# A change to a kernel

A Trainium2 kernel in raw Bass. Each change is traced through the code before it is run; then its result is given, and at the end why.

## The inputs

From the reference program:

~~~python
D_MODEL = 1024
BATCH = 1
SEQ = 4096
DEPTH = 1
D_MIX = D_MODEL
D_POOL = D_MIX // 2
D_MLSTM = D_MIX - D_POOL
POOL_WINDOWS = (2, 4, 8, 16)
N_POOL_GROUPS = len(POOL_WINDOWS)
POOL_GROUP_DIM = D_POOL // N_POOL_GROUPS
N_HEADS = 4
HEAD_DIM = D_MLSTM // N_HEADS
CONV_WIDTH = 4
CHUNK = 128
EPS = 1e-6
OFF_U = 0
OFF_ZP = OFF_U + D_POOL
OFF_Q = OFF_ZP + D_POOL
OFF_K = OFF_Q + D_MLSTM
OFF_V = OFF_K + D_MLSTM
OFF_O = OFF_V + D_MLSTM
OFF_ZM = OFF_O + D_MLSTM
OFF_G = OFF_ZM + D_MLSTM
D_IN_PROJ = OFF_G + 2 * N_HEADS
kernel_name = "hymba_pool_mlstm_adaln_block"
_drawn_inputs = setup_inputs
def setup_inputs(seed: int = 0) -> dict:
    key = jax.random.key(seed)
    ks = jax.random.split(key, 16)
    nrm = jax.random.normal
    f32 = jnp.float32
    x = nrm(ks[0], (BATCH, SEQ, D_MODEL), f32)
    c = nrm(ks[1], (BATCH, D_MODEL), f32)
    norm_g = 1.0 + 0.02 * nrm(ks[2], (DEPTH, D_MODEL), f32)
    w_ada = 0.5 * D_MODEL ** -0.5 * nrm(ks[3], (DEPTH, D_MODEL, 3 * D_MODEL), f32)
    b_ada = 0.01 * nrm(ks[4], (DEPTH, 3 * D_MODEL), f32)
    w_in = D_MODEL ** -0.5 * nrm(ks[5], (DEPTH, D_MODEL, D_IN_PROJ), f32)
    b_igate = 0.1 * nrm(ks[6], (DEPTH, N_HEADS), f32)
    b_fgate = jnp.linspace(3.0, 6.0, N_HEADS, dtype=f32)[None, :] + 0.1 * nrm(ks[7], (DEPTH, N_HEADS), f32)
    b_gates = jnp.concatenate([b_igate, b_fgate], axis=-1)
    conv_w = 0.5 * nrm(ks[8], (DEPTH, CONV_WIDTH, 2 * D_MLSTM), f32)
    conv_b = 0.02 * nrm(ks[9], (DEPTH, 2 * D_MLSTM), f32)
    w_pool = POOL_GROUP_DIM ** -0.5 * nrm(ks[10], (DEPTH, N_POOL_GROUPS, POOL_GROUP_DIM, POOL_GROUP_DIM), f32)
    ls_pool = 1.0 + 0.1 * nrm(ks[11], (DEPTH, D_POOL), f32)
    mh_norm_g = 1.0 + 0.02 * nrm(ks[12], (DEPTH, D_MLSTM), f32)
    w_out = D_MIX ** -0.5 * nrm(ks[13], (DEPTH, D_MIX, D_MODEL), f32)
    final_g = 1.0 + 0.02 * nrm(ks[14], (D_MODEL,), f32)
    return {"x": x, "c": c, "norm_g": norm_g, "w_ada": w_ada, "b_ada": b_ada,
            "w_in": w_in, "b_gates": b_gates, "conv_w": conv_w, "conv_b": conv_b,
            "w_pool": w_pool, "ls_pool": ls_pool, "mh_norm_g": mh_norm_g,
            "w_out": w_out, "final_g": final_g}
def setup_inputs(seed=0):
    import zlib
    import numpy as np
    out = dict(_drawn_inputs(seed))
    spreads = {}
    factors = {'norm_g': 8.0,
     'b_ada': 8.0,
     'conv_b': 64.0,
     'ls_pool': 3.945,
     'mh_norm_g': 64.0,
     'final_g': 8.827,
     'conv_w': 3.968}
    for name, (base, spread) in spreads.items():
        noise = np.random.default_rng([zlib.crc32(name.encode()), seed]).standard_normal(out[name].shape)
        drawn = base * np.exp(spread * noise) if base else spread * noise
        out[name] = __import__('jax').numpy.asarray(drawn.astype(out[name].dtype))
    for name, factor in factors.items():
        out[name] = (out[name] * factor).astype(out[name].dtype)
    return out
~~~

## The kernel

This version passes the check below. Parts that the changes do not touch are left out, as marked.

~~~python
from contextlib import ExitStack
import numpy as np
import concourse.bass as bass
from concourse import mybir
F32 = mybir.dt.float32
F32R = mybir.dt.float32r
BF16 = mybir.dt.bfloat16
ALU = mybir.AluOpType
ACT = mybir.ActivationFunctionType
AX = mybir.AxisListType
P = 128
D = 1024
KT = D // P
SEQ = 4096
BLK = 512
NB = SEQ // BLK
NC = BLK // P
NH = 4
CW = 4
WINDOWS = (2, 4, 8, 16)
EPS = 1e-6
OFF_U, OFF_ZP, OFF_Q, OFF_K, OFF_V, OFF_O, OFF_ZM, OFF_G = (512 * i for i in range(8))
# ... lines 23 to 27 left out
V_UNITS = KT
# ... lines 29 to 39 left out
V_LO = SLOT // 2
PREPS = 8
# ... lines 42 to 44 left out
K_ID, K_TRI, K_BIG, K_END = 0, 128, 256, 384
K_COR = 15 * NH
TASK = {}
# ... lines 48 to 77 left out
def build(nc, x, c, norm_g, w_ada, b_ada, w_in, b_gates, conv_w, conv_b, w_pool, ls_pool, mh_norm_g,
# ... lines 79 to 82 left out
    with ExitStack() as ctx:
        def sb(name, shape, dt=F32):
            return ctx.enter_context(nc.sbuf_tensor("sb_" + name, shape, dt))
        def bank(name):
            return ctx.enter_context(nc.psum_tensor("ps_" + name, [P, 512], F32))
        def sem(name):
            return ctx.enter_context(nc.semaphore(name))
        hT_hi, hT_lo = sb("hT_hi", [P, KT, BLK], F32R), sb("hT_lo", [P, KT, BLK], F32R)
# ... lines 91 to 100 left out
        mixp_hi = nc.alloc_sbuf_tensor_at("sb_mixp_hi", [P, NH, BLK], F32R, offset=mixp_at)
        mixp_lo = nc.alloc_sbuf_tensor_at("sb_mixp_lo", [P, NH, BLK], F32R, offset=mixp_at + NH * BLK * 4)
        mixm_hi, mixm_lo = sb("mixm_hi", [P, 2, NH, P], F32R), sb("mixm_lo", [P, 2, NH, P], F32R)
        qT, kT, oz = sb("qT", [P, NH, BLK]), sb("kT", [P, NH, BLK]), sb("oz", [P, NH, BLK])
        v = sb("v", [P, NC, NH, P + 1])
        shifted = sb("shifted", [P, 2, HALO + BLK])
        acc_cv = sb("acc_cv", [P, HALO + BLK])
# ... lines 108 to 115 stand in the diff
        x_in = sb("x_in", [P, 2, D])
        x_res = sb("x_res", [P, 2, D])
        full = [dmat, k_w]
        normed = qT[:, :, :].rearrange("p (a h) n -> p a (h n)", a=2)
        junk = tanh[:, :].bitcast(BF16)
        fg = sb("fg", [P, D])
        wpool = q_in
        cst = sb("cst", [P, K_END])
        warm = sb("warm", [P, NH, 15])
# ... lines 125 to 137 stand in the diff
        m_prev, m_last = sb("m_prev", [P, 20]), sb("m_last", [P, 16])
        mp_col = sb("mp_col", [16, 1])
        m_row = sb("m_row", [P, P])
# ... lines 141 to 149 stand in the diff
        sco = bank("sco")
        bro = bank("bro")
        num = [bank("num0"), bank("num1")]
        kv = [bank("kv0"), bank("kv1")]
# ... lines 154 to 159 stand in the diff
        ident, tri, bigm = cst[:, K_ID:K_ID + P], cst[:, K_TRI:K_TRI + P], cst[:, K_BIG:K_BIG + P]
        cst_loaded, par_loaded, misc_loaded = sem("cst_loaded"), sem("par_loaded"), sem("misc_loaded")
        rows_zeroed, mhalf_ready = sem("rows_zeroed"), sem("mhalf_ready")
        fg_loaded = sem("fg_loaded")
        ada_loaded, gate_loaded = [sem(f"ada_loaded{g}") for g in range(8)], [sem(f"gate_loaded{k}") for k in range(KT)]
# ... lines 165 to 167 left out
        wout_loaded = [sem(f"wout_loaded{k}") for k in range(KT)]
# ... lines 169 to 172 left out
        w_kept_done = [sem(f"w_kept_done{i}") for i in range(RING)]
        par_T, par_ready, c_tanh, silu_c_ready = sem("par_T"), sem("par_ready"), sem("c_tanh"), sem("silu_c_ready")
# ... lines 175 to 180 stand in the diff
        a_ready, diag_ready, m_ready = sem("a_ready"), sem("diag_ready"), sem("m_ready")
        inter_row_ready, expo_ready, expo_done = sem("inter_row_ready"), sem("expo_ready"), sem("expo_done")
# ... lines 183 to 190 left out
        bro_full, bro_free = sem("bro_full"), sem("bro_free")
# ... lines 192 to 198 left out
        num_done, kv_done, h_ready, c_done = sem("num_done"), sem("kv_done"), sem("h_ready"), sem("c_done")
# ... lines 200 to 210 left out
        def reach(eng, sem, value):
            if not (isinstance(value, int) and value <= 0):
                eng.wait_ge(sem, value)
        def unit_used(eng, b, m):
# ... lines 215 to 218 left out
            else:
                t, half = divmod(m - V_UNITS, 2)
# ... lines 221 to 228 left out
        def halves(m):
            if m % UNITS < V_UNITS:
                return slice(0, WV), slice(V_LO, V_LO + WV)
            return slice(0, 512), slice(512, 1024)
        def both(t, m):
            n, width = (V_LO, WV) if m % UNITS < V_UNITS else (512, 512)
# ... lines 235 to 240 stand in the diff
        def _(sp):
            def slot_free(b, m):
                if before(m) is not None:
                    unit_used(sp, b, before(m))
                elif slot(m) >= LOW:
                    reach(sp, acc_full, b * TASKS)
            def kept_wait(m):
                sp.wait_ge(w_kept_done[slot(m)], 16 * kept_count(m))
            def load_raw(m, b=0):
# ... lines 250 to 252 left out
                if m < V_UNITS:
                    src, dst = w_in_v[:, m, OFF_V:OFF_V + 512], w_raw[:, slot(m), V_LO:V_LO + 512]
                    sp.dma_start(w_raw[:, slot(m), V_LO + 512:V_LO + WV],
                                 w_in_v[:, m, OFF_G:OFF_G + 8]).then_inc(wg_loaded[m], 16)
                else:
                    name, i = TILES[(m - V_UNITS) // 2]
                    half = (m - V_UNITS) % 2
                    off = OFFSET[name] + P * i
                    src = w_in_v[:, 4 * half:4 * half + 4, off:off + P]
                    dst = w_raw[:, slot(m), 512:1024].rearrange("p (k n) -> p k n", n=P)
                sp.dma_start(dst, src).then_inc(w_loaded[slot(m)], 16)
            def keep_w(m, b=0):
                sp.wait_ge(w_lo_done, split_no(b, m) + 1)
                sp.dma_start(both(w_kept[m], m), both(w_split[:, slot(m), :], m).bitcast(F32)).then_inc(w_kept_done[slot(m)], 16)
            def load_w(b, m):
                slot_free(b, m)
                n = m % UNITS
                sp.dma_start(both(w_split[:, slot(n), :], m).bitcast(F32), both(w_kept[n], m)).then_inc(w_loaded[slot(n)], 16)
            def load_fold(f):
# ... lines 272 to 285 stand in the diff
            def store(b, j):
                sp.wait_ge(o_ready, b * NC + (j + 1))
                sp.dma_start(out[0, bass.ds(b * BLK + j * P, P), :], normed[:, j % 2, :]).then_inc(stored[j % 2], 16)
            sp.dma_start(cst[:, :], consts[:, 0:K_END]).then_inc(cst_loaded, 16)
            rows = hm[:, 0, :]
            sp.wait_ge(rows_zeroed, 1)
            for at, src in ((C_NG, norm_g[0].rearrange("(t p) -> t p", p=P)), (C_C, c[0].rearrange("(t p) -> t p", p=P)),
# ... lines 293 to 297 left out
                sp.dma_start(rows[at:at + src.shape[0], :], src).then_inc(par_loaded, 16)
            def load_ada(g):
                half, pair = g % 2, g // 2
                off = D * half + 256 * pair
                sp.dma_start(ada_raw[:, g, :, :], w_ada_v[:, :, off:off + 256]).then_inc(ada_loaded[g], 16)
            def load_gate(k):
                sp.wait_ge(ada_used, k // 2 + 1)
                sp.dma_start(gate_raw[:, k, :], w_ada_v[:, k, 2 * D:3 * D]).then_inc(gate_loaded[k], 16)
# ... lines 306 to 317 stand in the diff
            load_ada(3)
            load_raw(2)
# ... lines 320 to 403 left out
            for i in range(2):
                sp.wait_ge(stored[i], 16 * 2 * NB)
        @block.tensor
        def _(pe):
            def split3(dst, st_hi, st_lo, mv_hi, mv_lo, start, stop):
# ... lines 409 to 424 stand in the diff
            def ada(s):
                for g in (2 * s, 2 * s + 1):
                    pe.wait_ge(ada_loaded[g], 16)
                    for t in range(2):
                        at = 8 * (s // 2) + 4 * (g % 2) + 2 * (s % 2) + t
                        dst = acc[1][:, at:at + 1]
                        for k in range(ADA_SUMMED, KT):
                            pe.matmul(dst, ada_raw[:, g, k, chunk(t)], silu_c[:, k:k + 1], start=k == ADA_SUMMED, stop=False)
# ... lines 433 to 436 left out
            def turn_first(i):
# ... lines 438 to 443 left out
                c, half = i % NC, i // NC
# ... lines 445 to 447 left out
            def gate_broadcast():
                pe.wait_ge(gate_summed, 1)
                pe.wait_ge(v_copied_act, 1)
                for n in range(KT):
                    dst = kv[n // 4][:, chunk(n % 4)]
# ... lines 453 to 457 left out
            def one_block(b, last_block, first=False, second=False):
# ... lines 459 to 467 left out
                def tile(name, i):
                    dst = acc_wait(name, i)
# ... lines 470 to 546 left out
                for t, (name, i) in enumerate(TILES[:16]):
# ... lines 548 to 550 left out
                    if t == 0:
                        bro_wait(1)
                        pe.wait_ge(lf_ready, b + 1)
                        pe.matmul(bro[:, 0:16], tri, lf[:, :], start=True, stop=True)
                        pe.matmul(bro[:, 16:32], col(ones, 0), lf[:, :], start=True, stop=True).then_inc(bro_full, 1)
# ... lines 556 to 562 stand in the diff
                        pe.matmul(bro[:, 0:16], col(ones, 0), diag[:, :], start=True, stop=True).then_inc(bro_full, 1)
                    if t == 6:
                        bro_wait(4)
                        pe.wait_ge(m_ready, b + 1)
                        pe.transpose(bro[:, chunk(0)], m_row[:, :], ident).then_inc(bro_full, 1)
# ... lines 568 to 587 left out
                def numerator_and_update(j):
# ... lines 589 to 593 left out
                    for h in range(NH):
                        dst = num[h // 2][:, 129 * (h % 2):129 * (h % 2) + 129]
# ... lines 596 to 603 left out
                def hm_transposed(j):
                    bro_wait(5 + j)
                    pe.wait_ge(hm_ready, b * NC + (j + 1))
                    for h in range(NH):
                        last = pe.transpose(bro[:, chunk(h)], hm[:, h, :], ident)
                    last.then_inc(bro_full, 1)
                for j in range(NC):
# ... lines 611 to 613 left out
                    tile("zp", j)
# ... lines 615 to 620 stand in the diff
                    if first and i == 0:
                        pe.wait_ge(wout_lo_done, KT)
                    if i % 2 == 0:
                        pe.wait_ge(m_lo, b * NC + (j + 1))
                    for h in range(NH):
                        split3(dst[:, :], mixm_hi[:, j % 2, h, :], mixm_lo[:, j % 2, h, :],
                               wo_hi[:, NH + h, cols], wo_lo[:, NH + h, cols], h == 0, False)
                def out_p(i):
                    j, cols = i // 2, slice(512 * (i % 2), 512 * (i % 2) + 512)
                    dst = acc[TASK["out", i] % 2]
                    if i == 0:
                        pe.wait_ge(y_lo, b * NH + NH)
                    for g in range(NH):
# ... lines 634 to 657 stand in the diff
            one_block(NB - 1, True)
        @block.scalar
        def _(act):
            def split_w(m, b=0):
# ... lines 662 to 664 left out
                if m < V_UNITS:
# ... lines 666 to 679 stand in the diff
            def scale_first(c):
                act.wait_ge(x_rs_done, c + 1)
                src = (x_in, x_res)[c // 2][:, c % 2, :]
                act.activation(src, src, ACT.Copy, scale=x_rs[:, c % 2:c % 2 + 1]).then_inc(x_scaled, 1)
            def hi_first(i):
                c, half = i % NC, i // NC
                act.wait_ge(h_full, i + 1)
                act.activation(hT_hi[:, 4 * half:4 * half + 4, chunk(c)], full[i % 2][:, :, :], ACT.Copy).then_inc(h_hi, 1)
# ... lines 688 to 694 stand in the diff
                split_w(m)
            for i in range(PREPS):
# ... lines 697 to 699 left out
            def wout_high(k):
                act.wait_ge(wout_scaled, k + 1)
                act.activation(wo_hi[:, k, :], wo_raw[:, k, :], ACT.Copy).then_inc(wout_hi_done, 1)
            def one_block(b, last_block, first=False, second=False):
# ... lines 704 to 773 left out
                for t, (name, i) in enumerate(TILES[:16]):
# ... lines 775 to 779 left out
                    src, free = acc_wait(name, i)
# ... lines 781 to 849 left out
                for j in range(NC):
# ... lines 851 to 859 left out
                    src, free = acc_wait("u", j)
# ... lines 861 to 873 left out
                    reach(act, h_sq_done, b * NC + j)
                    if j >= 2 and not last_block:
                        prep_sq(b + 1, j - 2)
                        act.wait_ge(x_sq_done, (b + 1) * NC + (j - 1))
                    src, free = acc_wait("zp", j)
                    act.wait_ge(q_in_ready, b * NC + (j + 1))
                    if j < NC - 1:
# ... lines 881 to 886 stand in the diff
                    t = TASK["out", 2 * j + 1]
# ... lines 888 to 890 left out
                    elif j < 3 and not last_block:
                        act.wait_ge(x_sq_done, (b + 1) * NC + (j + 2))
                    else:
                        act.wait_ge(o_sq_done, b * NC + j)
                    act.activation(junk, x_res[:, j % 2, :], ACT.Square,
# ... lines 896 to 901 stand in the diff
                        prep_hi(b + 1, i + 1)
                    if i % 2:
                        out_sq(i // 2)
                    if i in (1, 3) and not last_block:
                        act.wait_ge(o_sq_done, b * NC + (i // 2 + 1))
# ... lines 907 to 912 stand in the diff
            one_block(NB - 1, True)
        @block.gpsimd
        def _(pool):
            def low_w(m, b=0):
# ... lines 917 to 920 left out
                nc.gpsimd.tensor_tensor(w_split[:, slot(m), lo], w_raw[:, slot(m), lo],
# ... lines 922 to 936 stand in the diff
                x_rsqrt(0, c)
            def lo_first(i):
                c, half = i % NC, i // NC
                pool.wait_ge(h_hi, i + 1)
                dst = slice(4 * half, 4 * half + 4), chunk(c)
                nc.gpsimd.tensor_tensor(hT_lo[:, dst[0], dst[1]], full[i % 2][:, :, :], hT_hi[:, dst[0], dst[1]].bitcast(F32),
                                        ALU.subtract).then_inc(h_lo, 1)
# ... lines 944 to 949 left out
            def one_block(b, last_block, first=False, second=False):
                def h_rsqrt(j):
                    rsqrt(h_var_done, b * NC + (j + 1), h_rs[:, :], h_var[:, :], h_rs_done)
# ... lines 953 to 958 left out
                for j in range(NC):
# ... lines 960 to 977 stand in the diff
            one_block(0, False, True)
# ... lines 979 to 982 left out
        def _(dve):
# ... lines 984 to 987 left out
            def step(ins):
                ins.then_inc(dve_step, 1)
                count[0] += 1
                did(dve_step, base[0] + count[0])
            def did(sem, value):
# ... lines 993 to 1019 stand in the diff
            for t in (halo_qk[:, :, :], halo_u[:, :, :], cmem[:, :, :], a_pad[:, :], m_row[:, :],
# ... lines 1021 to 1025 left out
            V.memset(rden[:, :], 0.0)
# ... lines 1027 to 1038 left out
            def sum_ada(g):
# ... lines 1040 to 1043 left out
                for k in range(1, ADA_SUMMED):
                    in_turn()
                    ins = V.scalar_tensor_tensor(buf[:, 0, :], buf[:, k, :], silu_c[:, k:k + 1], buf[:, 0, :], ALU.mult, ALU.add)
# ... lines 1047 to 1050 left out
            def modulation(h):
# ... lines 1052 to 1058 left out
                V.scalar_tensor_tensor(gain[:, four], gain[:, four], 1.0, par[:, C_NG + 4 * h:C_NG + 4 * h + 4],
                                       ALU.add, ALU.mult).then_inc(modulated, 1)
                did(modulated, h + 1)
            def full_first(i):
                c, half = i % NC, i // NC
                in_turn()
                dve.wait_ge(x_T, i + 1)
                if i >= 2:
                    dve.wait_ge(h_lo, i - 1)
                for n in range(4):
                    k = 4 * half + n
                    last = V.tensor_scalar(full[i % 2][:, n, :], turned[i][:, chunk(n)], gain[:, k:k + 1], shift[:, k:k + 1],
# ... lines 1071 to 1082 stand in the diff
            full_first(0)
            full_first(1)
# ... lines 1085 to 1093 left out
            def sum_gate(k):
# ... lines 1095 to 1098 left out
                else:
                    ins = V.scalar_tensor_tensor(gate_sum, gate_raw[:, k, :], silu_c[:, k:k + 1], gate_sum, ALU.mult, ALU.add)
# ... lines 1101 to 1115 left out
            def wout_low(k):
                in_turn()
                dve.wait_ge(wout_hi_done, k + 1)
                V.tensor_tensor(wo_lo[:, k, :], wo_raw[:, k, :], wo_hi[:, k, :].bitcast(F32),
                                ALU.subtract).then_inc(wout_lo_done, 1)
                did(wout_lo_done, k + 1)
# ... lines 1122 to 1127 stand in the diff
                base[0] = b * DVE_STEPS + setup_steps + (not first)
                def bro_read(u):
                    dve.wait_ge(bro_full, b * (B_USES - 1) + u)
# ... lines 1131 to 1176 left out
                def maxima():
                    in_turn()
                    bro_read(3)
                    for j in range(NC):
# ... lines 1181 to 1183 left out
                        ins = V.tensor_tensor(m_prev[:, n], m_last[:, s], b_cum[:, 16 + NH * j:16 + NH * j + NH], ALU.add)
# ... lines 1185 to 1206 left out
                for t, (name, i) in enumerate(TILES[:16]):
                    in_turn()
                    if name in "qk":
# ... lines 1210 to 1213 left out
                        for n in (2, 1, 0):
                            in_turn()
                            ins = V.scalar_tensor_tensor(conv[t % 2], sh[:, HALO - 3 + n:HALO - 3 + n + BLK], tap[n],
# ... lines 1217 to 1231 left out
                    elif name == "z":
                        src, free = acc_wait(name, i)
# ... lines 1234 to 1236 left out
                    else:
                        src, free = acc_wait(name, i)
# ... lines 1239 to 1267 left out
                def heads(j):
# ... lines 1269 to 1280 left out
                    step(V.reciprocal(rden[:, :], den[:, :]))
                    in_turn()
                    for q in range(2):
                        last = V.tensor_tensor(hm[:, 2 * q:2 * q + 2, :], pairs[q][:, :, 0:P], rows(rden[:, 2 * q:2 * q + 2]),
                                               ALU.mult)
                    last.then_inc(h_ready, 1)
                    did(h_ready, b * NC + (j + 1))
                def update_c(j):
                    in_turn()
                    dve.wait_ge(kv_done, b * NC + (j + 1))
                    for h in range(NH):
                        last = V.scalar_tensor_tensor(cmem[:, h, :], cmem[:, h, :], expo[:, 2, NH * j + h:NH * j + h + 1],
                                                      kv[h // 2][:, 129 * (h % 2):129 * (h % 2) + 129], ALU.mult, ALU.add)
                    last.then_inc(c_done, 1)
                    did(c_done, b * NC + (j + 1))
                def head_var(j):
                    in_turn()
                    dve.wait_ge(h_sq_done, b * NC + (j + 1))
                    V.tensor_scalar(h_var[:, :], h_sq[:, :], 1.0 / P, EPS, ALU.mult, ALU.add).then_inc(h_var_done, 1)
# ... lines 1300 to 1328 left out
                def windows(g):
# ... lines 1330 to 1334 left out
                    src = sh
                    for n in range(levels):
                        dst, lo, by = (shifted[:, 1, :], acc_cv[:, :])[n % 2], 2 ** (n + 1) - 1, 2 ** n
                        in_turn()
                        step(V.tensor_tensor(dst[:, lo:], src[:, lo:], src[:, lo - by:HALO + BLK - by], ALU.add))
                        src = dst
# ... lines 1341 to 1348 left out
                for j in range(NC):
# ... lines 1350 to 1362 left out
                    V.scalar_tensor_tensor(dmat[:, :, :].rearrange("p h t -> p (h t)"), sco[:, :], QK_SCALE,
                                           dmat[:, :, :].rearrange("p h t -> p (h t)"), ALU.mult,
                                           ALU.mult).then_inc(sco_free, 1)
                    did(sco_free, b * S_USES + (SCO["qk", j] + 1))
# ... lines 1367 to 1372 stand in the diff
                                           inter_row_all[:, :].rearrange("p (h t) -> p h t", t=P), ALU.mult,
                                           ALU.mult).then_inc(q_in_ready, 1)
                    did(q_in_ready, b * NC + (j + 1))
                    dve.wait_ge(k_T, b * NC + (j + 1))
                    V.tensor_tensor(k_w[:, :, :], kv[1][:, :].rearrange("p (h d) -> p h d", d=P),
                                    rows(expo[:, 1, NH * j:NH * j + NH]), ALU.mult).then_inc(k_w_ready, 1)
                    did(k_w_ready, b * NC + (j + 1))
                    if j > 0:
                        y_low(j - 1)
# ... lines 1382 to 1389 stand in the diff
                    V.scalar_tensor_tensor(silu_zp[:, :], tanh[:, :], 1.0, src[:, :], ALU.add, ALU.mult).then_inc(free, 1)
                    did(free, b * (TASKS // 2) + (TASK["zp", j] // 2 + 1))
# ... lines 1392 to 1399 stand in the diff
                    src, free = acc_wait("out", i)
                    if i % 2 == 0:
                        dve.wait_ge(res_loaded[j % 2], 16 * (b * 2 + (j // 2 + 1)))
                    V.tensor_tensor(x_res[:, j % 2, s], src[:, :], x_res[:, j % 2, s], ALU.add).then_inc(free, 1)
                    did(free, b * (TASKS // 2) + (TASK["out", i] // 2 + 1))
                def out_var(j):
                    s = slice(j % 2, j % 2 + 1)
                    in_turn()
                    dve.wait_ge(o_sq_done, b * NC + (j + 1))
                    V.tensor_scalar(o_var[:, s], o_sq[:, s], 1.0 / D, EPS, ALU.mult, ALU.add).then_inc(o_var_done, 1)
                    did(o_var_done, b * NC + (j + 1))
                def out_norm(j):
# ... lines 1412 to 1414 left out
                    V.scalar_tensor_tensor(normed[:, j % 2, :], x_res[:, j % 2, :], o_rs[:, j % 2:j % 2 + 1], fg[:, :],
                                           ALU.mult, ALU.mult).then_inc(o_ready, 1)
                    did(o_ready, b * NC + (j + 1))
                if first:
                    in_turn()
                    step(V.memset(warm[:, :, :], 1.0))
                heads(3)
# ... lines 1422 to 1432 stand in the diff
                        prep_full(b + 1, i)
# ... lines 1434 to 1449 stand in the diff
            for b in range(1, NB - 1):
                one_block(b, False)
# ... lines 1452 to 1470 left out
~~~

## The check

Each version is built for the chip and then run in the instruction-level simulator with its race detector on. The run must end, and the outputs must be finite and agree with the reference within bounds. A version can fail by a data race, a semaphore race, a deadlock, NaN or inf, wrong values, a read of memory that it has not written, or a refusal by the build. The simulator fills memory that was never written with NaN and refuses most reads of bytes that still belong to an earlier tile.

## Change 1, to the kernel above

~~~diff
--- before.py
+++ after.py
@@ -108,8 +108,8 @@
         tanh = sb("tanh", [P, BLK])
         halo_qk, halo_u = sb("halo_qk", [P, 8, CW - 1]), sb("halo_u", [P, NH, HALO])
         silu_zp = sb("silu_zp", [P, BLK])
-        dmat = sb("dmat", [P, NH, P])
-        q_in = sb("q_in", [P, NH, P])
+        dmat_q_in = sb("dmat_q_in", [P, 2, NH, P])
+        dmat, q_in = dmat_q_in[:, 0, :, :], dmat_q_in[:, 1, :, :]
         k_w = sb("k_w", [P, NH, P])
         hm = sb("hm", [P, NH, P])
         cmem = sb("cmem", [P, NH, P + 1])
@@ -125,13 +125,14 @@
         par = sb("par", [P, C_END])
         gain, shift = sb("gain", [P, KT]), sb("shift", [P, KT])
         silu_c = sb("silu_c", [P, KT])
-        mg4, ls2 = sb("mg4", [P, NH]), sb("ls2", [P, NH])
+        mg4_ls2 = sb("mg4_ls2", [P, 2, NH])
+        mg4, ls2 = mg4_ls2[:, 0, :], mg4_ls2[:, 1, :]
         bg = sb("bg", [P, 8])
         ones = sb("ones", [P, 1])
         g_pre = sb("g_pre", [P, NC, 8])
         g_abs, g_e, lf = sb("g_abs", [P, 16]), sb("g_e", [P, 16]), sb("lf", [P, 16])
         b_cum = sb("b_cum", [P, 32])
-        a_pad = sb("a_pad", [P, P])
+        a_pad, same_row = sb("a_pad", [P, 32]), sb("same_row", [P, P])
         inter_row = silu_zp[0:16, 0:P]
         aT, cmax, mp_diag = silu_zp[0:16, 0:P], silu_zp[0:16, P:2 * P], silu_zp[0:16, 2 * P:2 * P + 16]
         diag = sb("diag", [P, 16])
@@ -141,9 +142,10 @@
         m_row_all, inter_row_all = sb("m_row_all", [P, BLK]), sb("inter_row_all", [P, BLK])
         rows_kept = nc.dram_tensor("rows_kept", [2, 16, P], F32, kind="Internal").ap()
         expo = sb("expo", [P, 3, 16])
-        den, rden = sb("den", [P, NH]), sb("rden", [P, NH])
+        den_rden = sb("den_rden", [P, 2, NH])
+        den, rden = den_rden[:, 0, :], den_rden[:, 1, :]
         h_sq, h_var, h_rs = sb("h_sq", [P, NH]), sb("h_var", [P, NH]), sb("h_rs", [P, NH])
-        x_sq, x_var, x_rs = sb("x_sq", [P, 2]), sb("x_var", [P, 2]), sb("x_rs", [P, 2])
+        x_sq, x_var, x_rs = sb("x_sq", [P, 8]), sb("x_var", [P, 8]), sb("x_rs", [P, 8])
         o_sq, o_var, o_rs = sb("o_sq", [P, 2]), sb("o_var", [P, 2]), sb("o_rs", [P, 2])
         mhalf = sb("mhalf", [P, NH])
         acc = [bank("acc0"), bank("acc1")]
@@ -154,6 +156,9 @@
         turned = [num[0], num[1], num[0], num[1], acc[0], acc[1], acc[0], acc[1]]
         v_left = [kv[j // 2][:, 256 * (j % 2):256 * (j % 2) + 256] for j in range(NC)]
         v_right = [sco, bro, num[0], num[1]]
+        x_turned_to = [kT[:, :, 0:2 * P].rearrange("p h (a t) -> p h a t", a=2),
+                       dmat_q_in[:, :, :, :].rearrange("p a (h b) t -> p (a h) b t", b=2)]
+        x_sums_at = [kv[0][:, 384 + NC * i:384 + NC * i + NC] for i in range(2)]
         conv = [acc_cv[:, HALO:], hm[:, :, :].rearrange("p h t -> p (h t)")]
         fold_raw = [dmat[:, :, :].rearrange("p h t -> p (h t)"), x_in[:, 0, 0:512]]
         fold_turned = k_w
@@ -175,6 +180,7 @@
         gate_bc = sem("gate_bc")
         x_loaded = [sem("x_loaded0"), sem("x_loaded1")]
         x_sq_done, x_var_done, x_rs_done, x_scaled = sem("x_sq_done"), sem("x_var_done"), sem("x_rs_done"), sem("x_scaled")
+        x_summed, x_turned, same_row_ready = sem("x_summed"), sem("x_turned"), sem("same_row_ready")
         x_T, h_full, h_hi, h_lo = sem("x_T"), sem("h_full"), sem("h_hi"), sem("h_lo")
         g_pre_ready, g_abs_done, g_ln_done, lf_ready = sem("g_pre_ready"), sem("g_abs_done"), sem("g_ln_done"), sem("lf_ready")
         g_exp_done = sem("g_exp_done")
@@ -235,6 +241,12 @@
             return t[:, 0:2 * n].rearrange("p (h n) -> p h n", n=n)[:, :, 0:width]
         def chunk(j):
             return slice(P * j, P * j + P)
+        def x_count(nb, c):
+            return 32 + 128 * (nb - 1) + 64 * (c // 2 + 1) if nb else 16 * (c // 2 + 1)
+        def four_k(c, half):
+            return x_turned_to[c % 2][:, 2 * half:2 * half + 2, :, :]
+        def hT_part(t, c, half):
+            return t[:, 4 * half:4 * half + 4, chunk(c)].rearrange("p (a b) t -> p a b t", b=2)
         def col(t, n, m=P):
             return t[:, n:n + 1].broadcast_to([P, m])
         @block.sync
@@ -272,14 +284,19 @@
                 off = OFF_U + P * (f // 2)
                 sp.dma_start(fold_raw[f % 2].rearrange("p (k n) -> p k n", n=P),
                              w_in_v[:, 4 * (f % 2):4 * (f % 2) + 4, off:off + P]).then_inc(fold_loaded[f % 2], 16)
-            def load_x(nb, c, setup=False):
-                dst = x_in
-                if not setup:
-                    sp.wait_ge(x_T, nb * PREPS + (2 * c - 2))
-                elif c >= 2:
+            def load_x_first(c):
+                if c >= 2:
                     sp.wait_ge(x_sq_done, c - 1)
-                    dst = x_res
-                sp.dma_start(dst[:, c % 2, :], x[0, bass.ds(nb * BLK + c * P, P), :]).then_inc(x_loaded[c % 2], 16)
+                sp.dma_start((x_in, x_res)[c // 2][:, c % 2, :], x[0, c * P:c * P + P, :]).then_inc(x_loaded[c % 2], 16)
+            def load_x(nb, c):
+                if c >= 2 or nb > 1:
+                    sp.wait_ge(x_turned, (nb - 1) * NC + c - 1)
+                else:
+                    sp.wait_ge(x_T, PREPS)
+                tokens = x[0, bass.ds(nb * BLK + c * P, P), :].rearrange("(j r) (k q n) -> r k j q n", r=32, q=4, n=32)
+                for q in range(4):
+                    dst = x_in[32 * q:32 * q + 32, c % 2, :].rearrange("r (k j n) -> r k j n", k=KT, j=NC)
+                    sp.dma_start(dst, tokens[:, :, :, q, :]).then_inc(x_loaded[c % 2], 16)
             def load_res(b, j):
                 reach(sp, o_ready, b * NC + (j - 1))
                 sp.dma_start(x_res[:, j % 2, :], x[0, bass.ds(b * BLK + j * P, P), :]).then_inc(res_loaded[j % 2], 16)
@@ -306,12 +323,12 @@
             def load_wout(k):
                 sp.wait_ge(ada_used, 8)
                 sp.dma_start(wo_raw[:, k, :], w_out[0, P * k:P * k + P, :]).then_inc(wout_loaded[k], 16)
-            load_x(0, 0, True)
-            load_x(0, 1, True)
+            load_x_first(0)
+            load_x_first(1)
             load_ada(0)
             load_ada(1)
-            load_x(0, 2, True)
-            load_x(0, 3, True)
+            load_x_first(2)
+            load_x_first(3)
             load_ada(2)
             load_raw(0)
             load_raw(1)
@@ -409,16 +426,12 @@
                 pe.matmul(dst, st_hi, mv_hi, start=start, stop=False)
                 pe.matmul(dst, st_hi, mv_lo, start=False, stop=False)
                 return pe.matmul(dst, st_lo, mv_hi, start=False, stop=stop)
-            def prep(nb, p, src=x_in):
-                c, half = p // 2, p % 2
-                if half == 0:
-                    pe.wait_ge(x_scaled, nb * NC + (c + 1))
-                if p >= 2:
-                    pe.wait_ge(h_full, nb * PREPS + (p - 1))
-                for i in range(4):
-                    k = 4 * half + i
-                    last = pe.transpose(num[p % 2][:, chunk(i)], src[:, c % 2, chunk(k)], ident)
-                last.then_inc(x_T, 1)
+            def x_sums(nb, c):
+                if nb == 1 and c == 0:
+                    pe.wait_ge(same_row_ready, 1)
+                pe.wait_ge(x_sq_done, nb * NC + (c + 1))
+                pe.matmul(x_sums_at[c % 2], same_row[:, :], x_sq[:, NC * (c % 2):NC * (c % 2) + NC], start=True,
+                          stop=True).then_inc(x_summed, 1)
             pe.wait_ge(cst_loaded, 16)
             pe.wait_ge(par_loaded, 16 * 7)
             pe.transpose(acc[0][:, 0:P], hm[:, 0, :], ident).then_inc(par_T, 1)
@@ -556,7 +569,7 @@
                     if t == 2:
                         bro_wait(2)
                         pe.wait_ge(a_ready, b + 1)
-                        pe.transpose(bro[:, chunk(0)], a_pad[:, :], ident).then_inc(bro_full, 1)
+                        pe.transpose(bro[0:32, chunk(0)], a_pad[:, :], ident).then_inc(bro_full, 1)
                     if t == 4:
                         bro_wait(3)
                         pe.wait_ge(diag_ready, b + 1)
@@ -615,6 +628,8 @@
                     if j > 0:
                         hm_transposed(j - 1)
                     numerator_and_update(j)
+                    if j >= 2 and not last_block:
+                        x_sums(b + 1, j - 2)
                 def out_m(i):
                     j, cols = i // 2, slice(512 * (i % 2), 512 * (i % 2) + 512)
                     dst = acc_wait("out", i)
@@ -634,24 +649,16 @@
                         last = split3(dst[:, :], mixp_hi[:, g, chunk(j)], mixp_lo[:, g, chunk(j)],
                                       wo_hi[:, g, cols], wo_lo[:, g, cols], False, g == NH - 1)
                     last.then_inc(acc_full, 1)
-                def prep_next(p):
-                    if not last_block:
-                        if p == 0:
-                            pe.wait_ge(h_ready, b * NC + NC)
-                        prep(b + 1, p)
                 out_m(0)
                 out_m(1)
-                prep_next(0)
-                prep_next(1)
                 for i in range(8):
                     if i > 1:
                         out_m(i)
                     out_p(i)
                     if i == 1:
                         hm_transposed(3)
-                    if i in (2, 4, 6):
-                        prep_next(i)
-                        prep_next(i + 1)
+                    if i in (2, 4) and not last_block:
+                        x_sums(b + 1, i // 2 + 1)
             one_block(0, False, True)
             for b in range(1, NB - 1):
                 one_block(b, False, second=b == 1)
@@ -666,14 +673,28 @@
                     act.wait_ge(wg_loaded[m], 16)
                 hi, lo = halves(m)
                 act.activation(w_split[:, slot(m), hi], w_raw[:, slot(m), lo], ACT.Copy).then_inc(w_hi_done, 1)
-            def prep_sq(nb, c, src=x_in):
-                act.wait_ge(x_loaded[c % 2], 16 * (nb * 2 + (c // 2 + 1)))
-                act.activation(junk, src[:, c % 2, :], ACT.Square,
+            def square_first(c):
+                act.wait_ge(x_loaded[c % 2], x_count(0, c))
+                act.activation(junk, (x_in, x_res)[c // 2][:, c % 2, :], ACT.Square,
                                accum_out=x_sq[:, c % 2:c % 2 + 1]).then_inc(x_sq_done, 1)
+            def x_blocks(c):
+                return x_in[:, c % 2, :].rearrange("p (k j n) -> p j k n", k=KT, j=NC)
+            def prep_sq(nb, c):
+                act.wait_ge(x_loaded[c % 2], x_count(nb, c))
+                for j in range(NC):
+                    at = NC * (c % 2) + j
+                    last = act.activation(junk[:, 256 * j:256 * j + 256].rearrange("p (k n) -> p k n", n=32), x_blocks(c)[:, j, :, :],
+                                          ACT.Square, accum_out=x_sq[:, at:at + 1])
+                last.then_inc(x_sq_done, 1)
+            def prep_scale(nb, c):
+                act.wait_ge(x_rs_done, nb * NC + (c + 1))
+                for j in range(NC):
+                    at = NC * (c % 2) + j
+                    last = act.activation(x_blocks(c)[:, j, :, :], x_blocks(c)[:, j, :, :], ACT.Copy, scale=x_rs[:, at:at + 1])
+                last.then_inc(x_scaled, 1)
             def prep_hi(nb, p):
                 act.wait_ge(h_full, nb * PREPS + (p + 1))
-                act.activation(hT_hi[:, 4 * (p % 2):4 * (p % 2) + 4, chunk(p // 2)], full[p % 2][:, :, :],
-                               ACT.Copy).then_inc(h_hi, 1)
+                act.activation(hT_part(hT_hi, p // 2, p % 2), four_k(p // 2, p % 2), ACT.Copy).then_inc(h_hi, 1)
             act.wait_ge(par_ready, 1)
             act.activation(tanh[:, 0:KT], par[:, C_C:C_C + KT], ACT.Tanh, scale=0.5).then_inc(c_tanh, 1)
             act.wait_ge(silu_c_ready, 1)
@@ -688,7 +709,7 @@
             for half in range(2):
                 for c in (2 * half, 2 * half + 1):
                     reach(act, x_sq_done, c)
-                    prep_sq(0, c, (x_in, x_res)[half])
+                    square_first(c)
                 for c in (2 * half, 2 * half + 1):
                     scale_first(c)
             for m in range(4):
@@ -881,6 +902,8 @@
                         load_inter_row(j + 1)
                     tanh_wait(16 + j)
                     act.activation(tanh[:, :], src[:, :], ACT.Tanh, scale=0.5).then_inc(tanh_ready, 1)
+                    if j == 3 and not last_block:
+                        prep_scale(b + 1, 0)
                     if first and m + 2 < UNITS:
                         split_w(m + 3)
                 def out_sq(j):
@@ -896,6 +919,8 @@
                                    accum_out=o_sq[:, j % 2:j % 2 + 1]).then_inc(o_sq_done, 1)
                 y_high(3)
                 squares(3)
+                if not last_block:
+                    prep_scale(b + 1, 1)
                 for i in range(8):
                     if i % 2 == 0 and not last_block:
                         prep_hi(b + 1, i)
@@ -907,6 +932,8 @@
                         prep_sq(b + 1, 2 + i // 2)
                     if i in (1, 3):
                         m_high(2 + i // 2)
+                    if i in (3, 5) and not last_block:
+                        prep_scale(b + 1, i // 2 + 1)
             one_block(0, False, True)
             for b in range(1, NB - 1):
                 one_block(b, False, second=b == 1)
@@ -922,15 +949,15 @@
                                         w_split[:, slot(m), hi].bitcast(F32), ALU.subtract).then_inc(w_lo_done, 1)
             def prep_lo(nb, p):
                 pool.wait_ge(h_hi, nb * PREPS + (p + 1))
-                dst = slice(4 * (p % 2), 4 * (p % 2) + 4), chunk(p // 2)
-                nc.gpsimd.tensor_tensor(hT_lo[:, dst[0], dst[1]], full[p % 2][:, :, :], hT_hi[:, dst[0], dst[1]].bitcast(F32),
-                                        ALU.subtract).then_inc(h_lo, 1)
+                nc.gpsimd.tensor_tensor(hT_part(hT_lo, p // 2, p % 2), four_k(p // 2, p % 2),
+                                        hT_part(hT_hi, p // 2, p % 2).bitcast(F32), ALU.subtract).then_inc(h_lo, 1)
             def rsqrt(var_done, value, dst, src, done):
                 n = src.shape[1]
                 pool.wait_ge(var_done, value)
                 nc.gpsimd.tensor_tensor(dst, src, mhalf[:, 0:n], ALU.pow).then_inc(done, 1)
             def x_rsqrt(nb, c):
-                rsqrt(x_var_done, nb * NC + (c + 1), x_rs[:, c % 2:c % 2 + 1], x_var[:, c % 2:c % 2 + 1], x_rs_done)
+                at = slice(NC * (c % 2), NC * (c % 2) + NC) if nb else slice(c % 2, c % 2 + 1)
+                rsqrt(x_var_done, nb * NC + (c + 1), x_rs[:, at], x_var[:, at], x_rs_done)
             nc.gpsimd.memset(mhalf[:, :], -0.5).then_inc(mhalf_ready, 1)
             pool.wait_ge(mhalf_ready, 1)
             for c in range(NC):
@@ -960,18 +987,20 @@
                     m = 44 + 4 * j
                     if j > 0:
                         h_rsqrt(j - 1)
+                    if j == 3 and not last_block:
+                        x_rsqrt(b + 1, 0)
                     for n in range(m, m + 4):
                         if first and n < UNITS:
                             low_w(n)
-                        if n == m + 2 and j >= 2 and not last_block:
-                            x_rsqrt(b + 1, j - 2)
                 h_rsqrt(3)
+                if not last_block:
+                    x_rsqrt(b + 1, 1)
                 for i in range(8):
                     if i % 2 == 0 and not last_block:
                         prep_lo(b + 1, i)
                         prep_lo(b + 1, i + 1)
-                    if i in (1, 3) and not last_block:
-                        x_rsqrt(b + 1, 2 + i // 2)
+                    if i in (3, 5) and not last_block:
+                        x_rsqrt(b + 1, i // 2 + 1)
                     if i % 2:
                         j = i // 2
                         rsqrt(o_var_done, b * NC + (j + 1), o_rs[:, j % 2:j % 2 + 1], o_var[:, j % 2:j % 2 + 1], o_rs_done)
@@ -993,27 +1022,31 @@
                 latest[0] = (sem, value)
             def in_turn():
                 reach(dve, *latest[0])
-            def prep_scale(nb, c, src=x_in):
+            def var_first(c):
                 s = slice(c % 2, c % 2 + 1)
                 in_turn()
-                dve.wait_ge(x_rs_done, nb * NC + (c + 1))
-                V.tensor_scalar(src[:, c % 2, :], src[:, c % 2, :], x_rs[:, s], None, ALU.mult).then_inc(x_scaled, 1)
-                did(x_scaled, nb * NC + (c + 1))
+                dve.wait_ge(x_sq_done, c + 1)
+                V.tensor_scalar(x_var[:, s], x_sq[:, s], 1.0 / D, EPS, ALU.mult, ALU.add).then_inc(x_var_done, 1)
+                did(x_var_done, c + 1)
             def prep_var(nb, c):
-                s = slice(c % 2, c % 2 + 1)
                 in_turn()
-                dve.wait_ge(x_sq_done, nb * NC + (c + 1))
-                V.tensor_scalar(x_var[:, s], x_sq[:, s], 1.0 / D, EPS, ALU.mult, ALU.add).then_inc(x_var_done, 1)
+                dve.wait_ge(x_summed, (nb - 1) * NC + (c + 1))
+                V.tensor_scalar(x_var[:, NC * (c % 2):NC * (c % 2) + NC], x_sums_at[c % 2], 1.0 / D, EPS, ALU.mult,
+                                ALU.add).then_inc(x_var_done, 1)
                 did(x_var_done, nb * NC + (c + 1))
-            def prep_full(nb, p, first=False):
+            def prep_turn(nb, c):
                 in_turn()
-                dve.wait_ge(x_T, nb * PREPS + (p + 1))
-                if not first:
-                    dve.wait_ge(h_lo, nb * PREPS + (p - 1))
+                dve.wait_ge(x_scaled, nb * NC + (c + 1))
+                reach(dve, h_lo, nb * PREPS + 2 * (c - 2) + 2)
+                V.transpose(x_turned_to[c % 2].rearrange("p a b t -> p (a b) t") if c % 2 else x_turned_to[0],
+                            x_in[:, c % 2, :]).then_inc(x_turned, 1)
+                did(x_turned, (nb - 1) * NC + (c + 1))
+            def prep_full(nb, p):
+                in_turn()
+                dve.wait_ge(x_turned, (nb - 1) * NC + (p // 2 + 1))
                 for i in range(4):
-                    k = 4 * (p % 2) + i
-                    last = V.tensor_scalar(full[p % 2][:, i, :], num[p % 2][:, chunk(i)], gain[:, k:k + 1], shift[:, k:k + 1],
-                                           ALU.mult, ALU.add)
+                    k, at = 4 * (p % 2) + i, four_k(p // 2, p % 2)[:, i // 2, i % 2, :]
+                    last = V.tensor_scalar(at, at, gain[:, k:k + 1], shift[:, k:k + 1], ALU.mult, ALU.add)
                 last.then_inc(h_full, 1)
                 did(h_full, nb * PREPS + (p + 1))
             V.memset(hm[:, 0, :], 0.0).then_inc(rows_zeroed, 1)
@@ -1071,12 +1104,12 @@
                                            ALU.mult, ALU.add)
                 last.then_inc(h_full, 1)
                 did(h_full, i + 1)
-            prep_var(0, 0)
-            prep_var(0, 1)
+            var_first(0)
+            var_first(1)
             sum_ada(0)
             sum_ada(1)
-            prep_var(0, 2)
-            prep_var(0, 3)
+            var_first(2)
+            var_first(3)
             sum_ada(2)
             sum_ada(3)
             modulation(0)
@@ -1122,6 +1155,11 @@
             in_turn()
             dve.wait_ge(misc_loaded, 48)
             step(V.memset(den[:, :], 0.0))
+            step(V.tensor_reduce(same_row[:, 0:32], ident.rearrange("p (q c) -> p c q", q=4), AX.X, ALU.add))
+            in_turn()
+            V.tensor_copy(same_row[:, 32:P].rearrange("p (q c) -> p q c", q=3),
+                          same_row[:, 0:32].unsqueeze(1).broadcast_to([P, 3, 32])).then_inc(same_row_ready, 1)
+            did(same_row_ready, 1)
             setup_steps = count[0]
             def one_block(b, last_block, first=False):
                 count[0] = 0
@@ -1367,6 +1405,8 @@
                     if j > 0:
                         head_var(j - 1)
                         head_norm(j - 1)
+                    if j == 3 and not last_block:
+                        prep_var(b + 1, 0)
                     in_turn()
                     dve.wait_ge(inter_row_loaded, 16 * (b * NC + (j + 1)))
                     V.scalar_tensor_tensor(q_in[:, :, :], qT[:, :, chunk(j)], QK_SCALE,
@@ -1382,8 +1422,6 @@
                     windows(j)
                     if j == 2:
                         m_low(0)
-                    if j >= 2 and not last_block:
-                        prep_var(b + 1, j - 2)
                     in_turn()
                     src, free = acc_wait("zp", j)
                     dve.wait_ge(tanh_ready, b * TANHS + (17 + j))
@@ -1392,8 +1430,6 @@
                     y_mixed(j)
                     if 0 < j < 3:
                         m_mixed(j - 1)
-                    if j == 2 and not last_block:
-                        prep_scale(b + 1, 0)
                 def add_residual(i):
                     j, s = i // 2, slice(512 * (i % 2), 512 * (i % 2) + 512)
                     in_turn()
@@ -1422,11 +1458,13 @@
                 y_low(3)
                 update_c(3)
                 head_var(3)
+                if not last_block:
+                    prep_var(b + 1, 1)
                 m_mixed(2)
                 m_low(1)
                 head_norm(3)
                 if not last_block:
-                    prep_scale(b + 1, 1)
+                    prep_turn(b + 1, 0)
                 for i in range(8):
                     add_residual(i)
                     if i % 2 == 0 and not last_block:
@@ -1434,16 +1472,16 @@
                         prep_full(b + 1, i + 1)
                     if i in (2, 4, 6):
                         out_norm(i // 2 - 1)
-                    if i in (1, 3) and not last_block:
-                        prep_var(b + 1, 2 + i // 2)
+                    if i in (3, 5) and not last_block:
+                        prep_var(b + 1, i // 2 + 1)
                     if i % 2:
                         out_var(i // 2)
                     if i == 1:
                         m_mixed(3)
                     if i in (1, 3):
                         m_low(2 + i // 2)
-                    if i in (1, 3) and not last_block:
-                        prep_scale(b + 1, 2 + i // 2)
+                    if i in (1, 3, 5) and not last_block:
+                        prep_turn(b + 1, i // 2 + 1)
                 out_norm(3)
                 assert count[0] == DVE_STEPS + first, count[0]
             one_block(0, False, True)
~~~

### Trace

1. Hunks in order.
 - `dmat`/`q_in`, `mg4`/`ls2` and `den`/`rden` become halves of joint tensors. `a_pad` shrinks to [P,32] and `same_row` [P,P] is new. `x_sq`, `x_var`, `x_rs` grow to 8 columns.
 - `x_turned_to` aliases `kT[:, :, 0:2 * P]` and `dmat_q_in`. `x_sums_at` is `kv[0]` columns 384..387 and 388..391.
 - Semaphores `x_summed`, `x_turned`, `same_row_ready` are new, with helpers `x_count`, `four_k`, `hT_part`.
 - SP: `load_x` becomes four block-permuting DMAs. PE: `prep` gives way to `x_sums`, and `a_pad` is transposed into `bro[0:32]`.
 - ACT: four squares and four scales per chunk. Pool: `x_rsqrt` on 4 columns. DVE: `prep_var` reads PSUM, `prep_turn` is new, `prep_full` works in place, `same_row` is built, and the calls move.

2. Layout. Is the token/feature permutation right? The DMA places x[32j+r, 128k+32q+n] at partition 32q+r, column 128k+32j+n. The Trainium skill's Vector engine page says the transpose works on independent 32×32 blocks, so partition 32q+n, column 128k+32j+r receives it. That is feature 128k+p at token t. `four_k` puts k at 4·half+2a+b, and `prep_full` uses `i // 2, i % 2`; `hT_part` splits the same way. The layout is right.

3. Statistics. `x_sq` at partition 32q+r, column j holds a quarter sum of token 32j+r. `same_row[p,c]` is 1 when p%32 = c%32, so the matmul adds the four quarters and repeats the sum in every quadrant. Its operands are [P,128] and [P,4] fp32, output [P,4]. `mhalf[:, 0:n]` has the needed n = 4. `same_row[:, 0:32]` is written by the reduce; `in_turn()` precedes the copy, and PE waits on `same_row_ready`. The values agree.

4. Operand legality. The first transpose output is [P,4,2,128] against input [P,1024]; each 256-column run is contiguous, so no block straddles runs. Whether the builder demands equal shapes is not stated, a modest open risk. The `a_pad` transpose gives [32,128] into `bro[0:32, 0:128]`; the 16 alpha rows fit.

5. `x_loaded` counts. Setup gives each semaphore 32. Block 1: c=0 waits 32+64=96 and c=2 waits 160; 32 plus four DMAs of 16 twice matches. In the last prepared block, nb=7, c=3 waits 32+768+128=928, which equals 32+7·128. Could two chunks share the count in flight? c=2 waits `x_turned` ≥ 1, which follows c=0's full landing. At nb=2, c=0 waits 3, the turn of c=2. No mix-up exists.

6. Buffer reuse. Does `prep_turn(b + 1, 0)` overwrite live `kT`? DVE has already passed `k_T` for j=3 and its read of `sco` for qk 3, so the earlier PE reads are over. `dmat_q_in` is written at i=1, after `heads(3)`. Reuse by c=2 waits `h_lo` nb·8+2, and c=3 waits nb·8+4: exactly the low parts of c=0 and c=1. For nb=1, c=0 the value is 6 and c=1 is 8, both reached in setup.

7. Deadlock. For chunk 2: ACT i=1 squares, PE i=2 sums, DVE i=3 `prep_var`, Pool i=3 `x_rsqrt`, ACT i=3 `prep_scale`, DVE i=3 `prep_turn`, then `prep_full(4)` at i=4. For chunk 3: ACT i=3, PE i=4, then DVE/Pool/ACT/DVE at i=5, before `prep_full(6)`. For chunk 0: ACT j=2, PE end of j=2, DVE j=3 before `q_in`. Chunk 1 runs in j=3 and after `heads(3)`. No circle appears; the SP call sites are left out.

8. Removed waits. `prep` waited on `h_ready` and `h_full` to protect `num`; nothing now writes `num` there. `x_sums` writes `kv[0]` instead, so who else uses that bank? PE state updates write `kv[h // 2]`, columns 0..257 for heads 0 and 1, and DVE reads them in `update_c(j)` after `dve.wait_ge(kv_done, b * NC + (j + 1))`.

9. Does anything hold `x_sums(b + 1, 0)` behind `update_c(2)`? In block 0, PE runs `numerator_and_update(2)` and then `x_sums(1, 0)`, whose only waits are `same_row_ready` ≥ 1 and `x_sq_done` ≥ 5. The fifth increment comes from ACT's `prep_sq(1, 0)` at j=2, behind `reach(act, h_sq_done, 2)` and the load; it does not depend on the chunk-2 state update. `update_c(2)` starts once `kv_done` reaches 3, from the matmuls just before. The signal that would order them is `c_done` 3, and `x_sums` does not wait for it. The body of `numerator_and_update` is partly left out, but `update_c` consumes its result through `kv_done`.

10. Are columns 384..391 enough separation? The Trainium skill's PSUM page says a PE write and a VectorE read of one bank and quadrant collide at disjoint columns too, and asks for semaphores by bank. All 128 partitions are touched on both sides. So `update_c(2)` reading `kv[0]` and the `x_sums` matmul writing it are unordered.

11. Is it repeated? At j=3, `x_sums(1, 1)` waits `x_sq_done` ≥ 6, from ACT before its zp tanh; `update_c(3)` on DVE is likewise unordered with it. Later, `x_sums(1, 3)` on PE after `out_p(4)` writes `kv[0]`, while `prep_var(1, 2)` on DVE follows `add_residual(3)`. PE at i=4 waits only for the freeing by `add_residual(2)` and for ACT's square of chunk 3, which does not wait for `prep_var`. The two alternate column ranges share one bank.

12. The opposite edge: `prep_var(b + 1, 0)` at j=3 reads `kv[0]` before DVE makes `k_w` for j=3, and the update matmuls use that `k_w`, so this pair is ordered. `prep_var(1, 1)` against `x_sums(1, 2)` is ordered through `prep_turn(1, 0)`, the reload and the square.

13. Weighing. Arithmetic, counts and SBUF reuse hold. The missing order lies on bank `kv[0]`, first between `x_sums(1, 0)` and `update_c(2)` in block 0, before any wrong value could surface. The forecast is a PSUM bank conflict; the doubt is whether the detector judges by bank or only by overlapping bytes, plus the transpose's shape rule.

Verdict before the run: it fails with a data race (chance of passing: 37 in 100).

### Result

The version failed with a data race.

~~~text
PsumBankConflict: PSUM bank conflict (core 0): DVE READ(ps_kv0) and the earlier PE WRITE(ps_kv0) both use PSUM bank 6, partitions 0-31, and nothing orders them: the earlier instruction is PE instruction #971 and engine DVE is only synchronized with PE instructions through #970.
Prior Instruction I-2590 :  PE Matmult wait:S[x_sq_done]>=5 out=[dt.float32@ps_kv0_set+384:[[512, 128], [1, 4]]] in=[dt.float32@sb_x_sq_set:[[8, 128], [1, 4]], dt.float32@sb_same_row_set:[[128, 128], [1, 128]]] start_tensor_calc=True stop_tensor_calc=True tile_size=(128, 128) tile_position=(0, 0)  update:S[x_summed]++1
Current Instruction I-14883 : DVE TensorScalarPtr wait:S[kv_done]>=3 out=[dt.float32@sb_cmem_set:[[516, 128], [1, 129]]] in=[dt.float32@sb_cmem_set:[[516, 128], [1, 129]], dt.float32@sb_expo_set+40:[[48, 128], [1, 1]], dt.float32@ps_kv0_set:[[512, 128], [1, 129]]] op0=AluOpType.mult reverse0=False op1=AluOpType.add reverse1=False apply_transpose=False is_tensor_scalar_addr=False is_scalar_tensor_tensor=True is_tensor_tensor_scan=False negate_second_output=False 
~~~

## Trying a fix

Step 9 found this fault. PE #971 is `x_sums(1, 0)`, waiting only for `x_sq_done` 5; DVE I-14883 is `update_c(2)`, waiting for `kv_done` 3, covered by #970. Bank 6 is `kv[0]`. Step 11's pairs are mended too, with `prep_var(b + 1, 3)` against the next block's `v_left`.

~~~diff
--- before.py
+++ after.py
@@ -628,7 +628,11 @@
                     if j > 0:
                         hm_transposed(j - 1)
+                    if j == 3 and not last_block:
+                        pe.wait_ge(c_done, b * NC + 3)
+                        x_sums(b + 1, 0)
                     numerator_and_update(j)
-                    if j >= 2 and not last_block:
-                        x_sums(b + 1, j - 2)
+                    if j == 3 and not last_block:
+                        pe.wait_ge(c_done, b * NC + 4)
+                        x_sums(b + 1, 1)
                 def out_m(i):
                     j, cols = i // 2, slice(512 * (i % 2), 512 * (i % 2) + 512)
@@ -658,4 +662,6 @@
                     if i == 1:
                         hm_transposed(3)
+                    if i in (4, 6) and not last_block:
+                        pe.wait_ge(x_var_done, (b + 1) * NC + (i // 2 + 1))
                     if i in (2, 4) and not last_block:
                         x_sums(b + 1, i // 2 + 1)
~~~

`c_done` 3 and 4 put the first two sums behind `update_c`; `x_var_done` guards the last sum and the next block. Sum 0 moves behind `hm_transposed(2)`, yet stays before `numerator_and_update(3)`, whose `q_in` follows `prep_var(b + 1, 0)`, so no circle shows, provided `update_c(2)` likely precedes that `prep_var`. The added waits name increments that DVE makes without the later PE work. A hidden second fault, in reused SBUF or left-out waits, remains the main risk. Chance of passing: 77 in 100.

The patched version passed the check.

The run confirms that the order on `kv[0]` suffices for the check; the patched version was not run on a chip. The order of `x_sums(b + 1, 0)` behind `c_done` 3 cures the reported fault. Given up: `x_sums(b + 1, 0)` no longer runs at the end of j=2, and PE waits for `update_c(3)` before `out_m(0)`. No run tested the `x_var_done` waits alone. The one at i=6 rests on left-out lines: the printed code does not show that `prep_var(b + 1, 3)` and the next block's `v_left` were unordered, so that pair was not shown to need mending. The call of `update_c(2)` is also left out, so that no circle arises rests on the run. The fix text says that `x_sums(1, 0)` waits only for `x_sq_done` 5; it also waits for `same_row_ready`, which DVE raises in setup and which does not order it after `update_c(2)`.

## Why change 1 failed

The deciding rule comes from the Trainium skill's PSUM page: two engines must not use one bank and quadrant at once, disjoint columns included, so the spare columns of `x_sums_at` give no protection.

Before the change `prep` wrote `num`, and no statistics matmul touched `kv[0]` while `update_c` read it.

By that page, where the accesses overlap in time a chip raises `PSUM_COLLISION`, and the read mostly gets wrong data.

The trace in hindsight. The forecast was right. Step 9 decided it, with step 10's bank rule.

Step 11 is false in "waits only for the freeing by `add_residual(2)` and for ACT's square": at i=4, `out_m` also waits for `m_lo` ≥ b·4+3, met by `m_low(2)` at DVE i=1. That precedes `prep_var(1, 2)` at i=3, so the suspicion stands. This second fault is likely, but no run showed it. The patched version closes it with the `x_var_done` wait at i=4.

The result settles the bank-or-bytes doubt of step 13: disjoint columns are refused. The patched version settles step 4's shape doubt for the build.

Step 12's claim that the updates use that `k_w`, and step 9's update body, rest on left-out lines.

To carry over. When a matmul's result is moved into spare columns of a PSUM bank that another engine uses, check every read and write by other engines of that bank, in the quadrants that the matmul writes, for an order with the new write; a semaphore raised by the preceding matmul does not cover the one after it.
